# A change to a kernel

A Trainium2 kernel in Tile. Each change is traced through the code before it is run; then its result is given, and at the end why.

## The reference

~~~python
import jax, jax.numpy as jnp
from jax import lax
import numpy as np
D_MODEL = 2048
BATCH = 1
SEQ = 1024
DEPTH = 1
DEC_BATCH = 1
DEC_SEQ = 256
PAST_LEN = 128
HEAD_DIM = 128
N_HEADS_A = 8
N_KV_A = 2
N_HEADS_B = 8
D_A = N_HEADS_A * HEAD_DIM
D_KV_A = N_KV_A * HEAD_DIM
D_B = N_HEADS_B * HEAD_DIM
D_MIX = D_A + D_B
D_IN = D_A + 2 * D_KV_A + D_A + 4 * D_B
N_META = 16
GRID_W = 64
WIN_R_MAX = 8
WIN_C = 16
Q_BLOCK = 128
ROPE_THETA = 10000.0
EPS = 1e-6
kernel_name = "hymba_gqa_natten_encoder"
def rms_norm(x, w):
    xf = x.astype(jnp.float32)
    y = xf * lax.rsqrt(jnp.mean(xf * xf, axis=-1, keepdims=True) + EPS)
    return (y * w.astype(jnp.float32)).astype(x.dtype)
def split_points():
    sizes = [D_A, D_KV_A, D_KV_A, D_A, D_B, D_B, D_B, D_B]
    pts, acc = [], 0
    for s in sizes[:-1]:
        acc += s
        pts.append(acc)
    return pts
def axial_rope_tables(n_tok):
    t = jnp.arange(n_tok, dtype=jnp.int32)
    row = jnp.concatenate([jnp.full((N_META,), -1, jnp.int32), t // GRID_W]).astype(jnp.float32)
    col = jnp.concatenate([jnp.arange(N_META, dtype=jnp.int32), t % GRID_W]).astype(jnp.float32)
    half = HEAD_DIM // 2
    inv_freq = ROPE_THETA ** (-jnp.arange(0, half, 2, dtype=jnp.float32) / half)
    ang_r = row[:, None] * inv_freq[None, :]
    ang_c = col[:, None] * inv_freq[None, :]
    return (jnp.cos(ang_r), jnp.sin(ang_r), jnp.cos(ang_c), jnp.sin(ang_c))
def _rotate(x, cos, sin):
    x1, x2 = jnp.split(x, 2, axis=-1)
    c = cos[None, :, None, :]
    s = sin[None, :, None, :]
    return jnp.concatenate([x1 * c - x2 * s, x1 * s + x2 * c], axis=-1)
def apply_axial_rope(x, tabs):
    cr, sr, cc, sc = tabs
    xr, xc = jnp.split(x.astype(jnp.float32), 2, axis=-1)
    return jnp.concatenate([_rotate(xr, cr, sr), _rotate(xc, cc, sc)], axis=-1).astype(x.dtype)
def global_gqa(q, k, v):
    B, N = q.shape[0], q.shape[1]
    G = N_HEADS_A // N_KV_A
    scale = HEAD_DIM ** -0.5
    def attend(qb):
        L = qb.shape[1]
        qg = qb.reshape(B, L, N_KV_A, G, HEAD_DIM)
        s = jnp.einsum('blkgd,bskd->bkgls', qg, k).astype(jnp.float32) * scale
        p = jax.nn.softmax(s, axis=-1).astype(v.dtype)
        o = jnp.einsum('bkgls,bskd->blkgd', p, v)
        return o.reshape(B, L, D_A)
    o_meta = attend(q[:, :N_META])
    S = N - N_META
    nb = S // Q_BLOCK
    q_blocks = q[:, N_META:].reshape(B, nb, Q_BLOCK, N_HEADS_A, HEAD_DIM).transpose(1, 0, 2, 3, 4)
    o_real = lax.map(attend, q_blocks)
    o_real = o_real.transpose(1, 0, 2, 3).reshape(B, S, D_A)
    return jnp.concatenate([o_meta, o_real], axis=1)
def neighbourhood_tables(n_tok):
    rows = n_tok // GRID_W
    kr = min(WIN_R_MAX, rows)
    t = jnp.arange(n_tok, dtype=jnp.int32)
    r = t // GRID_W
    c = t % GRID_W
    r0 = jnp.clip(r - kr // 2, 0, rows - kr)
    c0 = jnp.clip(c - WIN_C // 2, 0, GRID_W - WIN_C)
    kr_idx = r0[:, None] + jnp.arange(kr, dtype=jnp.int32)[None, :]
    kc_idx = c0[:, None] + jnp.arange(WIN_C, dtype=jnp.int32)[None, :]
    key_idx = (kr_idx[:, :, None] * GRID_W + kc_idx[:, None, :]).reshape(n_tok, kr * WIN_C)
    off_r = kr_idx - r[:, None] + (WIN_R_MAX - 1)
    off_c = kc_idx - c[:, None] + (WIN_C - 1)
    bias_idx = (off_r[:, :, None] * (2 * WIN_C - 1) + off_c[:, None, :]).reshape(n_tok, kr * WIN_C)
    return key_idx, bias_idx
def neighbourhood_attention(q, k, v, rpb):
    B, N, H, Dh = q.shape
    S = N - N_META
    key_idx, bias_idx = neighbourhood_tables(S)
    W = key_idx.shape[1]
    rpb_flat = rpb.reshape(H, -1).astype(jnp.float32)
    scale = Dh ** -0.5
    qm, km, vm = q[:, :N_META], k[:, :N_META], v[:, :N_META]
    kx, vx = k[:, N_META:], v[:, N_META:]
    sm = jnp.einsum('bqhd,bkhd->bhqk', qm, km).astype(jnp.float32) * scale
    o_meta = jnp.einsum('bhqk,bkhd->bqhd', jax.nn.softmax(sm, axis=-1).astype(v.dtype), vm)
    def attend(args):
        qb, kidx, bidx = args
        kg = kx[:, kidx]
        vg = vx[:, kidx]
        s_win = jnp.einsum('bqhd,bqwhd->bhqw', qb, kg).astype(jnp.float32) * scale + rpb_flat[:, bidx][None]
        s_meta = jnp.einsum('bqhd,bkhd->bhqk', qb, km).astype(jnp.float32) * scale
        p = jax.nn.softmax(jnp.concatenate([s_meta, s_win], axis=-1), axis=-1).astype(v.dtype)
        return (jnp.einsum('bhqk,bkhd->bqhd', p[..., :N_META], vm)
                + jnp.einsum('bhqw,bqwhd->bqhd', p[..., N_META:], vg))
    nb = S // Q_BLOCK
    q_blocks = q[:, N_META:].reshape(B, nb, Q_BLOCK, H, Dh).transpose(1, 0, 2, 3, 4)
    o_real = lax.map(attend, (q_blocks, key_idx.reshape(nb, Q_BLOCK, W), bias_idx.reshape(nb, Q_BLOCK, W)))
    o_real = o_real.transpose(1, 0, 2, 3, 4).reshape(B, S, H * Dh)
    return jnp.concatenate([o_meta.reshape(B, N_META, H * Dh), o_real], axis=1)
def encoder_layer(h, norm_w, w_in, q_norm_a, k_norm_a, q_norm_b, k_norm_b, rpb, w_out, rope_tabs):
    B, N, _ = h.shape
    u = rms_norm(h, norm_w) @ w_in.astype(h.dtype)
    qa, ka, va, za, qb, kb, vb, zb = jnp.split(u, split_points(), axis=-1)
    qa = apply_axial_rope(rms_norm(qa.reshape(B, N, N_HEADS_A, HEAD_DIM), q_norm_a), rope_tabs)
    ka = apply_axial_rope(rms_norm(ka.reshape(B, N, N_KV_A, HEAD_DIM), k_norm_a), rope_tabs)
    va = va.reshape(B, N, N_KV_A, HEAD_DIM)
    ya = global_gqa(qa, ka, va) * jax.nn.silu(za)
    qb = rms_norm(qb.reshape(B, N, N_HEADS_B, HEAD_DIM), q_norm_b)
    kb = rms_norm(kb.reshape(B, N, N_HEADS_B, HEAD_DIM), k_norm_b)
    vb = vb.reshape(B, N, N_HEADS_B, HEAD_DIM)
    yb = neighbourhood_attention(qb, kb, vb, rpb) * jax.nn.silu(zb)
    y = jnp.concatenate([ya, yb], axis=-1) @ w_out.astype(h.dtype)
    return h + y
def setup_inputs(seed: int = 0) -> dict:
    key = jax.random.key(seed)
    ks = jax.random.split(key, 12)
    f32 = jnp.float32
    return {
        "x_prompt": jax.random.normal(ks[0], (BATCH, SEQ, D_MODEL), f32),
        "x_sample": jax.random.normal(ks[1], (DEC_BATCH, DEC_SEQ, D_MODEL), f32),
        "meta_tokens": jax.random.normal(ks[2], (N_META, D_MODEL), f32),
        "norm_w": 1.0 + 0.02 * jax.random.normal(ks[3], (DEPTH, D_MODEL), f32),
        "w_in": jax.random.normal(ks[4], (DEPTH, D_MODEL, D_IN), f32) * D_MODEL ** -0.5,
        "q_norm_a": 1.0 + 0.02 * jax.random.normal(ks[5], (DEPTH, HEAD_DIM), f32),
        "k_norm_a": 1.0 + 0.02 * jax.random.normal(ks[6], (DEPTH, HEAD_DIM), f32),
        "q_norm_b": 1.0 + 0.02 * jax.random.normal(ks[7], (DEPTH, HEAD_DIM), f32),
        "k_norm_b": 1.0 + 0.02 * jax.random.normal(ks[8], (DEPTH, HEAD_DIM), f32),
        "rpb": 0.1 * jax.random.normal(ks[9], (DEPTH, N_HEADS_B, 2 * WIN_R_MAX - 1, 2 * WIN_C - 1), f32),
        "w_out": jax.random.normal(ks[10], (DEPTH, D_MIX, D_MODEL), f32) * D_MIX ** -0.5,
    }
def reference(x_prompt, x_sample, meta_tokens, norm_w, w_in, q_norm_a, k_norm_a, q_norm_b, k_norm_b, rpb, w_out):
    def encode(x):
        B, S, _ = x.shape
        meta = jnp.broadcast_to(meta_tokens.astype(x.dtype)[None], (B, N_META, D_MODEL))
        h = jnp.concatenate([meta, x], axis=1)
        tabs = axial_rope_tables(S)
        for l in range(DEPTH):
            h = encoder_layer(h, norm_w[l], w_in[l], q_norm_a[l], k_norm_a[l],
                              q_norm_b[l], k_norm_b[l], rpb[l], w_out[l], tabs)
        return h[:, N_META:]
    y_prompt = encode(x_prompt)
    y_sample = encode(x_sample)
    return (y_prompt, y_sample)
_drawn_inputs = setup_inputs
def setup_inputs(seed=0):
    import zlib
    import numpy as np
    out = dict(_drawn_inputs(seed))
    spreads = {}
    factors = {'norm_w': 8.0,
     'q_norm_a': 8.0,
     'k_norm_a': 8.0,
     'q_norm_b': 8.0,
     'k_norm_b': 8.0,
     'rpb': 8.0}
    for name, (base, spread) in spreads.items():
        noise = np.random.default_rng([zlib.crc32(name.encode()), seed]).standard_normal(out[name].shape)
        drawn = base * np.exp(spread * noise) if base else spread * noise
        out[name] = __import__('jax').numpy.asarray(drawn.astype(out[name].dtype))
    for name, factor in factors.items():
        out[name] = (out[name] * factor).astype(out[name].dtype)
    return out
~~~

## The kernel

This version passes the check below. Parts that the changes do not touch are left out, as marked.

~~~python
from contextlib import ExitStack
import numpy as np
import concourse.bacc as bacc
import concourse.bass as bass
import concourse.bass_isa as bass_isa
import concourse.tile as tile
from concourse import mybir
from concourse.bass_utils import run_bass_kernel_spmd
from concourse.masks import make_identity
F32 = mybir.dt.float32
F32R = mybir.dt.float32r
BF16 = mybir.dt.bfloat16
# ... lines 13 to 32 left out
NH = 8
# ... lines 34 to 42 left out
WCH = 4
LAG = 6
TH = (NP + NS) // 2
NT = TH // P
FB = 512
FH = DM // 2
QA, KA, VA, ZA, QB_, KB, VB, ZB = 0, 8, 10, 12, 20, 28, 36, 44
AGAIN = {KA, VA, ZA} | {a + h for a in (QB_, KB, VB, ZB) for h in range(4, 8)}
class Kern:
    def __init__(self, tc, io):
        self.tc, self.nc, self.io = tc, tc.nc, io
    def split(self, hi, lo, full):
        nc = self.nc
        self.hi = nc.scalar.copy(hi, full).ins
        return nc.vector.tensor_tensor(out=lo, in0=full, in1=hi.bitcast(F32), op=ALU.subtract).ins
# ... lines 58 to 113 left out
    def square_x2(self, kt, rs):
        nc, n = self.nc, T2 // 2
        rb = self.scale2[0]
        for i, r in enumerate(rs):
            c = rb[:, n * i:n * i + n]
            with self.tc.issue_after(self.lasthi):
                nc.scalar.activation(c if kt == 0 else r, r, AF.Square, scale=DM ** -0.5)
            if kt:
                with self.tc.issue_after(self.lastsplit):
# ... lines 123 to 125 left out
    def load_all_x(self):
        nc = self.nc
        for kt in range(KT):
# ... lines 129 to 133 left out
            for h, l in ((ta[:, 0], ta[:, 1]), (tb[:, :NT2], tb[:, NX - NT2:])):
                r, n = l.bitcast(F32), l.shape[1]
                with self.tc.issue_after(self.early):
# ... lines 137 to 152 left out
    def strips(self, jobs, getx):
        nc, tc = self.nc, self.tc
        out = [[pool.tile([P, 512], F32, tag=tag, name="pp") for pool, tag in pools] for _, _, pools in jobs]
        for c in range(KT // WCH):
            ws = []
            for j, (s, _, _) in enumerate(jobs):
                wp = self.w if j < 2 else self.w1
                with tc.high_priority(offset=self.woff):
                    w = self.raw.tile([P, WCH, P], F32, tag="raw", name="wr")
                    cuts = ((0, 1), (1, WCH)) if self.projected == 3 and c == 0 and not self.second else ((0, WCH),)
                    for i, e in cuts:
                        self.lastw = nc.sync.dma_start(w[:, i:e], self.io["w_in"][s][:, c * WCH + i:c * WCH + e, :]).ins
                    wh = wp.tile([P, WCH, P], F32R, tag="wh", name="wh")
                    wl = wp.tile([P, WCH, P], F32R, tag="wl", name="wl")
                    if self.second and s not in AGAIN:
                        nc.sync.dma_start(wl[:].bitcast(F32), self.wld[s][:, c * WCH:(c + 1) * WCH, :])
                        nc.scalar.copy(wh[:], w[:])
                    else:
                        for i, e in cuts:
                            self.lastsplit = self.split(wh[:, i:e], wl[:, i:e], w[:, i:e])
                            self.lasthi = self.hi
                ws.append((wh, wl))
                if not self.second and s not in AGAIN:
                    nc.sync.dma_start(self.wld[s][:, c * WCH:(c + 1) * WCH, :], wl[:].bitcast(F32))
            for b in range(len(jobs[0][1])):
                for k in range(WCH):
# ... lines 179 to 181 left out
                    for (wh, wl), ps, (_, blocks, _) in zip(ws, out, jobs):
                        p, n = ps[b], blocks[b][1]
                        nc.tensor.matmul(p[:, :n], wh[:, k, :], xh[:, :n], start=first, stop=False)
                        nc.tensor.matmul(p[:, :n], wh[:, k, :], xl[:, :n], start=False, stop=False)
                        nc.tensor.matmul(p[:, :n], wl[:, k, :], xh[:, :n], start=False, stop=last)
        return out
    def qk_evac(self, ps, o, n, wc, rope, segs, full=None):
# ... lines 189 to 337 left out
        ps = self.sp.tile([P, 2, QB], F32, tag="sp", name="sp")
        ps = ps[:].rearrange("p a b -> p (a b)")
# ... lines 340 to 413 left out
    def bias_table(self, h, name, shape):
        tab = self.tab.tile([P, *shape], F32, tag="bt", name=name)
        with self.tc.issue_after(self.lastw):
# ... lines 417 to 450 left out
    def project(self, *parts):
        if not self.second:
            self.projected += len(parts)
            if self.projected > 18:
                next(self.sums, None)
# ... lines 456 to 458 left out
            if 0 <= kt < KT:
                with self.tc.issue_after(self.lastw):
# ... lines 461 to 466 left out
    def w_sums(self):
# ... lines 468 to 470 left out
        for k in range(8):
            for o in range(0, FH, FB):
# ... lines 473 to 477 left out
                yield
                with self.tc.issue_after(self.lastsplit):
# ... lines 480 to 485 left out
                yield
    def chunk1(self):
# ... lines 488 to 510 left out
                return kf, km.rearrange("p c m -> p (c m)")
            return s, [B0], evac
        def qb_strip(s, h, wc):
            q = self.s.tile([P, 2, QB], F32, tag="S", name="qs")
            q = q[:].rearrange("p a b -> p (a b)")
            def evac(ps):
                o, n = BQ
                self.qk_evac(ps[0], o, n, wc, None, [], q[:, :n])
                nc.sync.dma_start(self.qfd[h][:], q[:, NS:n])
                return q[:, :NS]
            return s, [BQ], evac
        def k_strip(s, g, wc, rope):
            kt_ = self.k.tile([P, 2, T1], F32R, tag="k1", name="kc1")
            def evac(ps):
                self.qk_evac(ps[0], 0, T1, wc, (ct, st) if rope else None, [(0, T1, kt_[:, 0, :], kt_[:, 1, :])])
                nc.sync.dma_start(self.kd[g][:], kt_[:, :, NS:].bitcast(F32))
                return kt_, self.copy_km(kt_[:, :, PM:])
            return s, [B0], evac
        def v_strip(s, g):
            loc = g > 1
            vs = self.v.tile([P, 2 if loc else 4, P], F32 if loc else F32R, tag="v0", name="vs")
            vm = self.v.tile([NMETA, 2, P], F32R, tag="vm1", name="vm")
            def evac(ps):
                vt = self.v_rows(ps[0], *B0)
                self.split(vm[:, 0:1, :], vm[:, 1:2, :], self.v_turn(vt, [PM], NMETA))
                if loc:
                    nc.scalar.copy(vs[:], self.v_turn(vt, [0, P]))
                else:
                    self.split(vs[:, :2, :], vs[:, 2:, :], self.v_turn(vt, [0, P]))
                self.rows_out(vt[:, NS:PM], C1P, self.vn[g], 0)
                for i, j in enumerate((0, 1, 0)):
                    nc.sync.dma_start(self.vmd[g][NMETA * i:NMETA * (i + 1)], vm[:, j, :].bitcast(F32))
                return vs, self.load_vm(g)
            return s, [B0], evac
        def q_strip(s, h, wc, rope):
            q = self.s.tile([P, 2, QB], F32R, tag="S", name="qs")
            def evac(ps):
                o, n = BQ
                qp = [self.ev.tile([P, C1P], F32R, tag="ev", name="qp") for _ in range(2)]
                self.qk_evac(ps[0], o, n, wc, (ct[:, o:o + n], st[:, o:o + n]) if rope else None,
                             [(0, NS, q[:, 0, :], q[:, 1, :]), (NS, C1P, qp[0][:], qp[1][:])])
                for i in range(2):
                    nc.sync.dma_start(self.qd[h][:, i, :], qp[i][:].bitcast(F32))
                return q
            return s, [BQ], evac
        def z_strip(s, h):
            z = self.mx.tile([P, QB], F32, tag="mx", name="zs")
            def evac(ps):
                zp = self.ev.tile([P, C1P], F32, tag="ev", name="zp")
                self.z_evac(ps[0], *BQ, [(0, NS, z[:]), (NS, C1P, zp[:])])
                nc.sync.dma_start(self.zd[h][:, :C1P], zp[:])
                return z
            return s, [BQ], evac
        def run(h, q, z, k, v, vm, tab):
            k, km = k
            ydst = self.yd[h // 8][:, NP // P:, h % 8, :]
            if tab is not None:
                self.attend_sample(q, z[:], k, km, v, vm[:], tab, ydst)
                return
            keys = [(k[:, 0, P * j:P * j + P], k[:, 1, P * j:P * j + P]) for j in range(2)]
            self.attend(q, z[:], keys, km, [(v[:, j, :], v[:, 2 + j, :]) for j in range(2)], vm[:], ydst)
        pr = self.project
        kw, qw, kwb, qwb = (self.nqkw[:, i:i + 1] for i in (1, 0, 3, 2))
        for g in range(2):
            if g == 0:
                self.consts = [(self.qkw[:], io["qkw"]), (ct, io["ropec"][:, :T1]), (st, io["ropes"][:, :T1])]
                k, (v, vm), z = pr(k_strip(KA, 0, kw, True), v_strip(VA, 0), z_strip(ZA, 0))
                self.woff = 300
            else:
                k, = pr(k_strip(KA + g, g, kw, True))
                (v, vm), = pr(v_strip(VA + g, g))
            for h in range(4 * g, 4 * g + 4):
                if h:
                    z, = pr(z_strip(ZA + h, h))
                q, = pr(q_strip(QA + h, h, qw, True))
                run(h, q, z, k, v, vm, None)
        for h in range(8):
            kj, qj = kb_strip(KB + h, 2 + h, kwb), qb_strip(QB_ + h, 8 + h, qwb)
            k, = pr(kj)
            vj, zj = v_strip(VB + h, 2 + h), z_strip(ZB + h, 8 + h)
# ... lines 591 to 600 stand in the diff
        self.second = True
        self.xs = {}
        self.rb, self.eb = self.scale2
        rope = self.tab.tile([P, 2, T2], F32, tag="bt", name="rope2")
        ct, st = rope[:, 0, :], rope[:, 1, :]
        self.consts = [(ct, io["ropec"][:, T1:]), (st, io["ropes"][:, T1:])]
        self.load_all_x()
        BL = [(0, NB), (NB, T2 - NB)]
        def k_first(g):
            t = self.k.tile([P, 2 * NP + 2 * NMETA], F32R, tag="k1", name="kf", align_bytes=ALIGN)
            k, m = (x.rearrange("p (i n) -> p i n", i=2) for x in (t[:, :2 * NP], t[:, 2 * NP:]))
            nc.sync.dma_start(k[:, :, :C1P].bitcast(F32), self.kd[g][:, :, :C1P])
            nc.sync.dma_start(m.bitcast(F32), self.kd[g][:, :, C1P:])
            return k, self.copy_km(m)
        def k_strip(s, g, wc, rope):
            k, km = k_first(g)
            def evac(ps):
                for p, (o, n) in zip(ps, BL):
                    rp = (ct[:, o:o + n], st[:, o:o + n]) if rope else None
                    self.qk_evac(p, o, n, wc, rp, [(0, n, k[:, 0, C1P + o:C1P + o + n], k[:, 1, C1P + o:C1P + o + n])])
                return k, km
            return s, BL, evac
        def v_rows_of(s, g):
            def evac(ps):
                for p, (o, n) in zip(ps, BL):
                    self.rows_out(self.v_rows(p, o, n), n, self.vn[g], C1P + o)
            return s, BL, evac
        def v_tiles(g):
            h, l = (self.v.tile([P, 8, P], F32R, tag=f"v{i}", name="va", align_bytes=ALIGN) for i in range(2))
            nc.sync.dma_start(l[:].bitcast(F32), self.vn[g][:].rearrange("(t p) d -> p t d", p=P))
            nc.scalar.copy(h[:], l[:].bitcast(F32))
            nc.vector.tensor_tensor(out=l[:], in0=l[:].bitcast(F32), in1=h[:].bitcast(F32), op=ALU.subtract)
            return [(h[:, j, :], l[:, j, :]) for j in range(8)], self.load_vm(g)
        def v_windows(h):
            v = []
            for i in range(2):
                t = self.v.tile([P, 8, P], F32, tag=f"v{i}", name="vw", align_bytes=ALIGN)
                for j in range(2):
                    o = 32 * WIN0[2 * i + j]
                    nc.sync.dma_start(t[:, 4 * j:4 * j + 4, :], self.vn[2 + h][:].rearrange("(t p) d -> p t d", t=4)[o:o + P])
                    v.append(t[:, 4 * j:4 * j + 4, :])
            return v, self.load_vm(2 + h)
        def q_strip(s, h, wc, rope):
            q = self.q.tile([P, 2, NP], F32R, tag="q", name="q", align_bytes=ALIGN)
            nc.sync.dma_start(q[:, :, :C1P].bitcast(F32), self.qd[h][:])
            def evac(ps):
                for p, (o, n) in zip(ps, BL):
                    rp = (ct[:, o:o + n], st[:, o:o + n]) if rope else None
                    self.qk_evac(p, o, n, wc, rp, [(0, n, q[:, 0, C1P + o:C1P + o + n], q[:, 1, C1P + o:C1P + o + n])])
                return q
            return s, BL, evac
        def z_strip(s, h):
            z = self.z.tile([P, NP], F32, tag="z", name="z")
            nc.sync.dma_start(z[:, :C1P], self.zd[h][:, :C1P])
            def evac(ps):
                for p, (o, n) in zip(ps, BL):
                    self.z_evac(p, o, n, [(0, n, z[:, C1P + o:C1P + o + n])])
                return z
            return s, BL, evac
        def qk_late(s, wc, dst):
            def evac(ps):
                for p, (o, n) in zip(ps, BL):
                    self.qk_evac(p, o, n, wc, None, [(0, n, dst[:, o:o + n], None)])
            return s, BL, evac
        def z_late(s, dst):
            def evac(ps):
                for p, (o, n) in zip(ps, BL):
                    zt = self.ev.tile([P, n], F32, tag="ev", name="zt")
                    self.z_evac(p, o, n, [(0, n, zt[:])])
                    nc.sync.dma_start(dst[:, C1P + o:C1P + o + n], zt[:])
            return s, BL, evac
        def k_load(g):
            k = self.k.tile([P, NP + NMETA], F32, tag="k1", name="kfull", align_bytes=ALIGN)
            nc.sync.dma_start(k[:, :C1P], self.kfd[g][:, :C1P])
            nc.sync.dma_start(k[:, C1P:NP], self.k2d[g][:])
            nc.sync.dma_start(k[:, NP:], self.kfd[g][:, C1P:])
            km = self.k.tile([P, 8, NMETA], F32R, tag="km", name="km")[:, :7]
            full = [k[:, NP:].unsqueeze(1).to_broadcast([P, n, NMETA]) for n in (4, 3)]
            nc.scalar.copy(km[:, :4], full[0])
            nc.vector.tensor_tensor(out=km[:, 4:], in0=full[1], in1=km[:, :3].bitcast(F32), op=ALU.subtract)
            return k, km.rearrange("p c m -> p (c m)")
        def q_load(h):
            qf = self.qf.tile([P, NP], F32, tag="qf", name="qfull")
            nc.sync.dma_start(qf[:, :C1P], self.qfd[h][:])
            nc.sync.dma_start(qf[:, C1P:], self.q2d[h][:])
            q = self.q.tile([P, 2, NP], F32R, tag="q", name="q", align_bytes=ALIGN)
            self.split(q[:, 0, :], q[:, 1, :], qf[:])
            return q, qf
        def z_load(h):
            z = self.z.tile([P, NP], F32, tag="z", name="z")
            nc.sync.dma_start(z[:], self.zd[h][:])
            return z
        def strips_of(t):
            return t.rearrange("p (g r) -> p g r", g=4)
        def run_block(h, b, q, z, k, v, tab):
            k, km = k
            v, vm = v
            if tab is not None:
                c = slice(64 * b, 64 * b + 64)
                q, qf = q
                self.attend_strip(q, qf, strips_of(z[:])[:, :, c], k, km, v[b], vm[:], tab, b,
                                  self.yd[1][:, b // 2:NP // P:2, h - 8, 64 * (b % 2):64 * (b % 2) + 64])
                return
            c = slice(QB * b, QB * b + QB)
            keys = [(k[:, 0, o:o + P], k[:, 1, o:o + P]) for o in range(0, NP, P)]
            self.attend(q[:, :, c], z[:, c], keys, km, v, vm[:], self.yd[0][:, 2 * b:2 * b + 2, h, :])
        def run(h, q, z, k, v, tab):
            for b in range(4):
                run_block(h, b, q, z, k, v, tab)
        def local_blocks():
            def load(h):
                k, v = k_load(2 + h), v_windows(h)
                tab, q, z = self.bias_table(h, "bt", (3, 384)), q_load(8 + h), z_load(8 + h)
                return q, z, k, v, tab
            tiles = load(0)
            for h in range(NH):
                for b in range(4):
                    run_block(8 + h, b, *tiles)
                    if b == 3 and h + 1 < NH:
                        tiles = load(h + 1)
                    yield
        pr = self.project
        kw, qw, kwb, qwb = (self.nqkw[:, i:i + 1] for i in (1, 0, 3, 2))
        late = []
        for h in range(NH):
            late += [v_rows_of(VB + h, 2 + h), qk_late(KB + h, kwb, self.k2d[2 + h]), qk_late(QB_ + h, qwb, self.q2d[8 + h]),
                     z_late(ZB + h, self.zd[8 + h])]
        def fill(n):
            for _ in range(min(n, len(late))):
                pr(late.pop(0))
        for g in range(2):
            if g == 0:
                k, _ = pr(k_strip(KA, 0, kw, True), v_rows_of(VA, 0))
            else:
                k, = pr(k_strip(KA + g, g, kw, True))
                pr(v_rows_of(VA + g, g))
            v = v_tiles(g)
            for h in range(4 * g, 4 * g + 4):
                z, = pr(z_strip(ZA + h, h) + (((self.sp, "sp"),) if h == 0 else ()))
                q, = pr(q_strip(QA + h, h, qw, True))
                run(h, q, z, k, v, None)
                fill(FILL)
        self.blocks = local_blocks()
# ... lines 744 to 750 stand in the diff
        cur = self.nc.cur_bb.bb.instructions
        last = {}
        for n, i in enumerate(cur):
            if n >= traced and i.engine in last:
                self.tc.add_manual_dep(i, last[i.engine], mybir.DependencyInfo(
                    mybir.DependencyClass.NoSync, mybir.DependencyReason.DATA), reason="in_order")
            last[i.engine] = i.name
        return len(cur)
    def y_load(self, p, t):
        def half(i, h):
            r = self.yr.tile([P, 8, P], F32, tag="yr", name="yr")
            self.nc.sync.dma_start(r[:], self.yd[i][:, NT * h + t])
            return r[:]
        if p in (1, 2):
            los = [self.w.tile([P, WCH, P], F32R, tag="wl", name="yl") for _ in range(2)]
            for i, l in enumerate(los):
                self.lasty = self.nc.sync.dma_start(l[:].bitcast(F32), self.yd[p - 1][:, t, WCH * i:WCH * i + WCH]).ins
            return los
        return [half(*x) for x in {7: [(0, 0), (0, 1)], 5: [(0, 1), (1, 1)], 6: [(0, 0)], 3: [(1, 0)], 4: [(1, 1)]}[p]]
    def y_operand(self, p, t, r):
        nc = self.nc
        if p in (1, 2):
            his, los, full = [], r, [l[:].bitcast(F32) for l in r]
            for l, f in zip(los, full):
                his.append(self.w.tile([P, WCH, P], F32R, tag="wh", name="yh"))
                self.split(his[-1][:], l[:], f)
            return his, los
        if p == 4:
            v = r[0]
        elif p == 7:
            v = r[0]
            nc.vector.tensor_tensor(out=v, in0=v, in1=r[1], op=ALU.subtract)
        else:
            v = self.ysum[t][:]
            a, b, op = {5: (r[0], r[-1], ALU.add), 6: (v, r[0], ALU.subtract), 3: (r[0], v, ALU.subtract)}[p]
            nc.vector.tensor_tensor(out=v, in0=a, in1=b, op=op)
        his, los = [], []
        for i in range(2):
            his.append(self.w.tile([P, WCH, P], F32R, tag="wh", name="yh"))
            los.append(self.w.tile([P, WCH, P], F32R, tag="wl", name="yl"))
            self.split(his[i][:], los[i][:], v[:, WCH * i:WCH * i + WCH])
        return his, los
    def w_load(self, p, j):
        b, k = divmod(j, 8)
        src = {1: (0, 0), 2: (8, 0), 3: (8, FH)}.get(p)
        r = self.xb.tile([P, FB], F32, tag="xb", name="ww", align_bytes=ALIGN)[:]
        if src is None:
            self.nc.sync.dma_start(r, self.td[p][:, k, FB * b:FB * b + FB])
        else:
            self.nc.sync.dma_start(r, self.io["w_out"][:, src[0] + k, src[1] + FB * b:][:, :FB])
        return r
    def w_operand(self, r):
        w = self.x.tile([P, 2, FB], F32R, tag="xa", name="wm", align_bytes=ALIGN)
        self.split(w[:, 0, :], w[:, 1, :], r)
        return w
    def x_load(self, p, t, b):
        if p not in (2, 7, 3, 4):
            return None
        o = self.ob.tile([P, FB], F32, tag="o", name="o")
        c, h = {2: (0, 0), 7: (1, 1), 3: (1, 0), 4: (0, 1)}[p]
        self.nc.sync.dma_start(o[:], self.io["xr"][:, NT * h + t, FH * c + FB * b:][:, :FB])
        return o
    def products(self, ws, y):
        nc = self.nc
        ps = self.pq.tile([P, FB], F32, tag="pq", name="pq")
        for k in range(8):
            wh, wl = ws[k][:, 0, :], ws[k][:, 1, :]
# ... lines 818 to 824 stand in the diff
        def add(out, a, b, op=ALU.add):
            nc.vector.tensor_tensor(out=out, in0=a, in1=b, op=op)
        if p == 1:
            self.U[i] = (self.us if i < 8 else self.raw).tile([P, FB], F32, tag="u" if i < 8 else "raw", name="u")
            nc.scalar.copy(self.U[i][:], ps)
            return None
        if p == 5:
            self.V[i] = self.vs.tile([P, FB], F32, tag="v", name="v")
            nc.scalar.copy(self.V[i][:], ps)
            return None
        u = self.U[i][:]
        if p == 6:
            add(u, ps, u)
            add(self.V[i][:], self.V[i][:], u)
            return None
        if p in (2, 4):
            add(o[:], o[:], u)
            add(o[:], o[:], ps, ALU.add if p == 2 else ALU.subtract)
            return o
        add(o[:], o[:], self.V[i][:])
        add(o[:], ps, o[:])
        if p == 7:
            add(u, ps, u)
        return o
    def store(self, o, p, t, b):
        c, h = {2: (0, 0), 7: (1, 1), 3: (1, 0), 4: (0, 1)}[p]
        self.nc.sync.dma_start(self.io["y"][:, NT * h + t, FH * c + FB * b:][:, :FB], o[:])
    def outproj(self, end_attention):
        self.U, self.V = {}, {}
        order = (1, 2, 5, 6, 7, 3, 4)
        N = 2 * NT * len(order)
        def step(n):
            q, r = divmod(n, 2 * NT)
            return order[q], *divmod(r, 2)
        def tile_of(m):
            return order[m // NT], m % NT
        M = NT * len(order)
        yr, ys, wr, ws, x, out = {}, {}, {}, {}, {}, {}
        def load_y(m):
            if m < M and m not in yr:
                yr[m] = self.y_load(*tile_of(m))
        def make_y(m):
            if m < M:
                load_y(m)
                ys[m] = self.y_operand(*tile_of(m), yr.pop(m))
        def load_w(q, j):
            if q < len(order):
                wr[q, j] = self.w_load(order[q], j)
        def make_w(q, j):
            if q < len(order):
                ws[q, j] = self.w_operand(wr.pop((q, j)))
        load_y(0)
        for j in range(16):
            if j == 12:
                load_y(1)
            load_w(0, j)
        make_y(0)
        for j in range(16):
            make_w(0, j)
        traced = None
        for n in range(N):
            p, t, b = step(n)
            q, m = n // (2 * NT), n // 2
            if n == 2 * NT - 1:
                for _ in self.blocks:
                    pass
            if n == 2 * NT:
                end_attention()
                traced = len(self.nc.cur_bb.bb.instructions)
            if n - 2 in out:
                self.store(out.pop(n - 2), *step(n - 2))
            last = t == NT - 1
            if NT - 3 <= t < NT - 1:
                with self.tc.issue_after(self.lasty):
                    for j in range(4):
                        load_w(q + 1, 8 * (t - NT + 3) + 4 * b + j)
            if q:
                for i in (n, n + 1, n + 2):
                    if i < N and i not in x:
                        x[i] = self.x_load(*step(i))
            direct = m + 1 < 2 * NT
            if direct:
                (load_y, make_y)[b](m + 1)
            elif m + 2 < M:
                load_y(m + 2)
            if b == 0 and not direct:
                make_y(m + 1)
            ps = self.products([ws[q, 8 * b + k] for k in range(8)], ys[m])
            if last:
                for k in range(8):
                    make_w(q + 1, 8 * b + k)
# ... lines 916 to 923 stand in the diff
            self.store(out[n], *step(n))
    def build(self):
        tc, nc, io = self.tc, self.nc, self.io
        self.woff = 300
        nc.scalar.preload_act_table_set("natural_log_exp_and_others")
        with tc.tile_pool(name="dr", bufs=1, space=DRAM) as dp, tc.tile_pool(name="const", bufs=1) as cp, \
                tc.tile_pool(name="raw", bufs=3) as self.raw, tc.tile_pool(name="w", bufs=4) as self.w:
            self.kd = [dp.tile([P, 2, NMETA + C1P], F32, name=f"kd{g}") for g in range(2)]
            self.kfd = [dp.tile([P, NMETA + C1P], F32, name=f"kfd{g}") for g in range(10)]
            self.vn = [dp.tile([NP, P], F32, name=f"vn{g}") for g in range(10)]
            self.vmd = [dp.tile([M3, P], F32, name=f"vmd{g}") for g in range(10)]
            self.qd = [dp.tile([P, 2, C1P], F32, name=f"qd{h}") for h in range(8)]
            self.qfd = [dp.tile([P, C1P], F32, name=f"qfd{h}") for h in range(16)]
            self.zd = [dp.tile([P, NP], F32, name=f"zd{h}") for h in range(16)]
            self.k2d = [dp.tile([P, T2], F32, name=f"k2d{g}") for g in range(10)]
            self.q2d = [dp.tile([P, T2], F32, name=f"q2d{h}") for h in range(16)]
            self.yd = [dp.tile([P, 2 * NT, 8, P], F32, name=f"yd{i}") for i in range(2)]
            self.x2d = [dp.tile([P, T2], F32, name=f"x2d{k}") for k in range(KT)]
            self.wld = [dp.tile([P, KT, P], F32, name=f"wld{c}") for c in range(52)]
            self.td = {p: dp.tile([P, 8, FH], F32, name=f"td{p}") for p in (5, 6, 7, 4)}
            self.ident = cp.tile([P, P], F32, name="ident")
            make_identity(nc, self.ident)
            self.nw = cp.tile([P, KT], F32, name="nw")
            self.nqkw = cp.tile([P, 4], F32, name="nqkw")
            self.qkw = cp.tile([P, 4], F32, name="qkw")
            with ExitStack() as ps, ExitStack() as es_y:
                def pool(stack, name, bufs, **kw):
                    setattr(self, name, stack.enter_context(tc.tile_pool(name=name, bufs=bufs, **kw)))
                for name, bufs in (("sp", 2), ("op", 1), ("tp", 1)):
                    pool(ps, name, bufs, space=PSUM)
                es_pp, es_one, es_x, es_attn, es_proj, es_late = (ExitStack() for _ in range(6))
                kw = {"reuse_waits": "tile"}
                pool(ps, "pad", 1, side="right")
                self.pad.tile([P, 24], F32, name="pad")
                pool(es_one, "one2", 1, side="right")
                pool(es_pp, "pp", 4, space=PSUM)
                pool(ps, "mt", 1)
                self.meta_tiles()
                work = (("s", 5), ("ph", 2), ("sm", 2), ("mx", 2), ("t", 6))
                raw = self.raw
                with ExitStack() as es_1:
                    pool(es_1, "x", 16, side="right")
                    for name, bufs in (("raw", 5), ("tab", 1), ("k", 1), ("v", 1), *work, ("y", 2), ("one", 1), ("ev", 9), ("xr", 10), ("w1", 2)):
                        pool(es_1, name, bufs)
                    self.chunk1()
                self.raw = raw
                pool(es_x, "x", 16, side="right", **kw)
                pool(es_x, "xb", 16, side="right", **kw)
                pool(es_proj, "ev", 8, side="right", **kw)
                for name, bufs in (("k", 1), ("v", 1), ("tab", 1), ("q", 1), ("z", 1), *work, ("y", 1), ("qf", 1)):
                    pool(es_attn, name, bufs, **kw)
                self.chunk2()
                es_proj.close()
                es_pp.close()
                pool(es_y, "pq", 4, space=PSUM, **kw)
                pool(es_late, "us", 8, side="right", **kw)
                def end_attention():
                    es_attn.close()
                    for name, bufs in (("yr", 4), ("ysp", 1), ("vs", 2 * NT), ("ob", 5)):
                        pool(es_y, name, bufs, **kw)
                    self.ysum = [self.ysp.tile([P, 8, P], F32, tag=f"ys{k}", name="ysum") for k in range(NT)]
                self.outproj(end_attention)
                es_late.close()
                es_x.close()
                es_one.close()
def _grid(rows):
    g, c, r, b = np.meshgrid(np.arange(rows // 4), np.arange(8), np.arange(4), np.arange(8), indexing="ij")
    r, c = (4 * g + r).reshape(-1), (8 * c + b).reshape(-1)
    return r * 64 + c, r, c
def _constants():
    half = 64
    inv = (np.float32(10000.0) ** (-np.arange(0, half, 2, dtype=np.float32) / np.float32(half))).astype(np.float32)
    (_, rs, cs), (_, rp, cp) = _grid(NS // 64), _grid(NP // 64)
    rows = np.concatenate([rs, rp[:C1P], np.full(NMETA, -1), rp[C1P:]]).astype(np.float32)
    cols = np.concatenate([cs, cp[:C1P], np.arange(NMETA), cp[C1P:]]).astype(np.float32)
    ar = inv[:, None] * rows[None, :]
    ac = inv[:, None] * cols[None, :]
    c = np.concatenate([np.cos(ar), np.cos(ar), np.cos(ac), np.cos(ac)]).astype(np.float32)
    s = np.concatenate([-np.sin(ar), np.sin(ar), -np.sin(ac), np.sin(ac)]).astype(np.float32)
    return {"ropec": c, "ropes": s}
def _bias(rpb):
# ... lines 1005 to 1012 left out
    return np.where(ok, rpb[:, dr, dc], np.float32(NEG)).reshape(NH, P, 3, 384)
def _bias_sample(rpb):
# ... lines 1015 to 1021 left out
    return np.where(ok, rpb[:, dr, dc], np.float32(NEG)).reshape(NH, P, 2 * HALF)
# ... lines 1023 to 1029 left out
def kernel(x_prompt, x_sample, meta_tokens, norm_w, w_in, q_norm_a, k_norm_a, q_norm_b, k_norm_b, rpb, w_out):
# ... lines 1031 to 1036 left out
    ins = {
# ... lines 1038 to 1044 left out
    outs = {"y": (P, 2 * NT, DM)}
    nc = bacc.Bacc("TRN2", target_bir_lowering=False, num_devices=1, dynamic_dma_scratch_size=4096)
    io = {k: nc.dram_tensor(f"in_{k}", v.shape, mybir.dt.from_np(v.dtype), kind="ExternalInput").ap() for k, v in ins.items()}
# ... lines 1048 to 1050 left out
    r = run_bass_kernel_spmd(nc, [{f"in_{k}": v for k, v in ins.items()}], core_ids=[0])
# ... lines 1052 to 1055 left out
~~~

## The check

Each version is built for the chip and then run in the instruction-level simulator with its race detector on. The run must end, and the outputs must be finite and agree with the reference within bounds. A version can fail by a data race, a semaphore race, a deadlock, NaN or inf, wrong values, a read of memory that it has not written, or a refusal by the build. The simulator fills memory that was never written with NaN and refuses most reads of bytes that still belong to an earlier tile. Tile gives a tile its slot at its first write; tiles of one tag take their slots in the order in which the code first writes them, while other ready work may be reordered; a deadlock over slots is found when the kernel is built.

## Change 1, to the kernel above

~~~diff
--- before.py
+++ after.py
@@ -591,10 +591,10 @@
             if h < 7:
                 q, = pr(qj)
                 (v, vm), = pr(vj)
+                z, = pr(zj)
             else:
                 (v, vm), = pr(vj)
-                q, = pr(qj)
-            z, = pr(zj)
+                q, z = pr(qj, zj)
             run(8 + h, q, z, k, v, vm, self.bias_table(h, "bs", (2 * HALF,))[:])
     def chunk2(self):
         nc, io = self.nc, self.io
@@ -744,7 +744,7 @@
         n, done = len(late), 0
         for i in range(n):
             fill(1)
-            while done < 4 * (NH - 1) and done * n < 4 * (NH - 1) * (i + 1):
+            while done < 4 * (NH - 1) and done * n < 4 * (NH - 1) * (i + 1 + max(0, i + 5 - n) / 3):
                 next(self.blocks)
                 done += 1
     def in_order(self, traced):
@@ -818,7 +818,7 @@
             yh, yl = (a[k // WCH][:, k % WCH, :] for a in y)
             nc.tensor.matmul(ps[:], yh, wh, start=k == 0, stop=False)
             nc.tensor.matmul(ps[:], yh, wl, start=False, stop=False)
-            nc.tensor.matmul(ps[:], yl, wh, start=False, stop=k == 7)
+            self.lastmm = nc.tensor.matmul(ps[:], yl, wh, start=False, stop=k == 7).ins
         return ps[:]
     def out_sums(self, p, i, ps, o):
         nc = self.nc
@@ -916,8 +916,9 @@
             o = self.out_sums(p, 2 * t + b, ps, x.pop(n, None))
             if o:
                 out[n] = o
-            if 2 < n < 2 * NT:
-                next(self.blocks, None)
+            if n < 2 * NT:
+                with self.tc.issue_after(self.lastmm):
+                    next(self.blocks, None)
             if traced:
                 traced = self.in_order(traced)
         for n in sorted(out):
~~~

### Trace

1. The diff, hunk by hunk.
 - Hunk 1 (`chunk1`): for local head 7, `q` and `z` are projected by one call, `q, z = pr(qj, zj)`. For heads 0 to 6 the `z` call only moves into the branch. It touches `pp` banks, tags `wh`, `wl`, `raw`, `S`, `mx`, and the counters `projected` and `sums`.
 - Hunk 2 (end of `chunk2`): the pacing bound of `next(self.blocks)` gains `max(0, i + 5 - n) / 3`. It touches the trace order of the late strips against the loads of `k2d`, `q2d`, `vn`, `zd`.
 - Hunk 3 (`products`): the last matmul's instruction is kept as `self.lastmm`.
 - Hunk 4 (`outproj`): blocks are advanced for every `n < 2 * NT`, under `issue_after(self.lastmm)`, where before it was `2 < n < 2 * NT`.

2. Hunk 1, operands and slots. Both jobs have blocks `[BQ]`, so the loop `for b in range(len(jobs[0][1]))` has one trip and both use the same columns. The first call of `chunk1` already runs three jobs, and `strips` gives jobs 0 and 1 `self.w`. Per chunk two `wh` and two `wl` tiles are taken of 4 slots each, and two `raw` tiles of 5. Two of the 4 `pp` banks are open, each with its own accumulation group started by `start=first`, so neither clears the other's bits. The q evacuation returns `q[:, :NS]` and z's returns `z`, which is what `run` receives. The body of `project` is partly left out, but its multi-part return is used by `k, (v, vm), z = pr(...)`. Nothing here breaks.

3. Hunk 1, counters. Does one call fewer starve `self.sums`? Parts for the global heads are 3 + 7 + 10 = 20, and the local ones add 32, giving 52. Calls with `projected > 18` were 19..52, that is 34; now 50 jumps to 52, so 33. `w_sums` yields twice per `(k, o)`, 8 × 2 × 2 = 32 times, and the 32nd `next` reaches the last yield, past the last sums. 33 is enough.
 The formula for `kt` is left out. If it depends on `projected`, the value 51 is skipped. The sums beginning after 18 suggests 16 trips from 3 to 18, but the printed lines do not decide it, and the verdict does not rest on it.

4. Hunk 2, what each `next` traces. `local_blocks` starts with `tiles = load(0)`, then runs block 0 and yields at `next` 1. At `b == 3` it runs the block and then does `tiles = load(h + 1)` before the yield. So `next` 4 holds `load(1)`, `next` 8 holds `load(2)`, and `next` 28 (h = 6, b = 3) holds `load(7)`.
 `load(7)` reads `vn[9]`, `k2d[9]`, `q2d[15]` and, by `z_load(15)`, `nc.sync.dma_start(z[:], self.zd[h][:])`, all NP columns of `zd[15]`.

5. Who writes these? `late` holds 32 entries, four per head in the order `v_rows_of`, `qk_late` for k, `qk_late` for q, `z_late`. Entry 31, the last, is `z_late(ZB + 7, self.zd[15])`, which writes `dst[:, C1P + o:C1P + o + n]`. The only other write of `zd[15]` is in `chunk1`'s `z_strip`, `self.zd[h][:, :C1P]`. So `load(7)` must be traced after all 32 pops, that is in iteration i = n - 1, after `fill(1)`.

6. The old bound. `done * n < 28 * (i + 1)`. At i = n - 2 the target is 28 - 28/n. `FILL` is left out; for n up to 28 (at least one pop of the earlier `fill(FILL)` calls per head gives n of 24 or less) 28/n is at least 1, so `done` stops at 27 or less and `next` 28 waits for i = n - 1. This is the margin of the passing code, and it is exactly one iteration.

7. The new bound, by hand, with E = `max(0, i + 5 - n) / 3`:
 - i = 0 (n above 5): E = 0, unchanged.
 - i = n - 5: E = 0.
 - i = n - 4: E = 1/3, bound 28 × (n - 3 + 1/3).
 - i = n - 3: E = 2/3, bound 28 × (n - 2 + 2/3), i.e. target 28 - 37.3/n. For n = 24 this is 26.4, so `done` = 27; for n = 16, 25.7, so 26. `next` 28 is not reached.
 - i = n - 2: E = 3/3 = 1.0 exactly, bound 28 × (n - 1 + 1) = 28n. With `done` = 27, `27 * n < 28 * n` is true, and `27 < 28` too, so `next` 28 runs and `done` becomes 28.
 - i = n - 1: `fill(1)` pops entry 31; the while loop does nothing.
 This holds for any n of at least 2, whatever `FILL` is.

8. Consequence. At i = n - 2, 31 of 32 late strips have been traced. `next` 28 traces `load(7)`, and `z_load(15)` reads columns `C1P:NP` of `zd[15]`, which no traced instruction has written. Could Tile reorder the later write in front? Its dependencies come from trace order, so the `z_late` store, traced after, is a write after that read and must wait for it. Could the columns hold other data? `zd` tiles are separately named DRAM tiles in the `bufs=1` pool `dr`; no printed line writes `zd[15]` there. The bytes are the simulator's NaN fill. Entries 28 to 30 (`vn[9]`, `k2d[9]`, `q2d[15]`) are popped in time, so only `z` is affected.
 If the run went on, `z` of head 7 goes into `attend_strip` for blocks 28 to 31 and so into `yd[1]` and `y`.

9. Correction to be tested: does an earlier head's load also come too soon? `load(6)` sits in `next` 24 and needs 28 pops, i ≥ n - 5. At i = n - 6 the bound is 28 × (n - 5), as before, so nothing changed there. The fault is only `load(7)`.

10. Hunks 3 and 4. `self.lastmm` is set in `products`, called before the new `with` in the same trip, so the name exists. Its edge goes from later TensorE instructions to an earlier one, so the edges alone close no cycle. TH = 640, NT = 5, `2 * NT` = 10. Four blocks remain after 28, now at n = 0..3 rather than 3..6; no `load` is left in them, since `h + 1 < NH` is false at head 7. The first read of `yd[1]`, `load_y(5)` at n = 8, still follows all of them. The flush at n = 9 finds nothing.

11. Weighing. The read of `zd[15][:, C1P:]` ahead of its store is fixed by trace order and happens on every schedule. It comes in `chunk2`, before any output is formed. The symptom is NaN, but the first fault met is the read of DRAM that nothing has written. The forecast is a failure by a read of unwritten memory, with NaN downstream as the other name it could get.

Verdict before the run: it reads memory that it has not written, or goes out of bounds (chance of passing: 3 in 100).

### Result

The version produced NaN or inf.

~~~text
NonfiniteError: zd15_138 has 100352 nan elements, 76.5625%
~~~

## Trying a fix

Steps 7 and 8 found it: `zd15` is `zd[15]`, and 100352 NaN elements over 128 partitions are 784 of 1024 columns (76.5625%), the unwritten `C1P:NP`. This repair holds `next` 28 until i = n - 1; capping `done` preserves the earlier pacing up to 27.

~~~diff
--- before.py
+++ after.py
@@ -745,5 +745,5 @@
         for i in range(n):
             fill(1)
-            while done < 4 * (NH - 1) and done * n < 4 * (NH - 1) * (i + 1 + max(0, i + 5 - n) / 3):
+            while done < 4 * (NH - 1) - (i < n - 1) and done * n < 4 * (NH - 1) * (i + 1 + max(0, i + 5 - n) / 3):
                 next(self.blocks)
                 done += 1
~~~

At i = n - 2 the cap stops `done` at 27; at i = n - 1, `fill(1)` traces the last `z_late` before `next` 28 traces `load(7)`. The total stays 28, so four blocks remain for n = 0 to 3, before `load_y(5)`. The build already succeeded with the merged call and the new edges. What remains is a fault later in `outproj` that the NaN hid, or a slot order altered by the shifted block; both look unlikely. Chance of passing: 90 in 100.

The patched version passed the check.

The run confirms the order: with `done` held at 27, the read of `zd[15]` follows its store, so the patch cures the fault; the patched version was not run on a chip. It gives up the change's early trace of block 3 of head 6, which shares `next` 28 with `load(7)`. A separate `yield` before `tiles = load(h + 1)` could free that block, with the counts adjusted. The merged call and the new edges passed together with the patch.

## Why change 1 failed

The deciding rule is Tile's, not a line of the code: it takes dependencies from trace order, so a load is ordered behind only the stores traced before it, and `load(7)` must be traced after the last `late` entry.

The passing kernel's bound, 28 × (i + 1), protected this by leaving the 28th `next` to i = n - 1, after the last `fill(1)`.

A chip would be harmed too (not run): head 7 would be gated with whatever that DRAM held.

The trace in hindsight. The forecast named the right fault; the check reported it as NaN, the other name that step 11 allowed, but found it in `zd15` itself and not downstream. Steps 7 and 8 decided it and hold. Step 3 left the `kt` formula open and guessed from "beginning after 18"; the patched version keeps the paired `pr(qj, zj)` and passes, so skipping the value 51 does no harm that the check sees. Step 7 did not need the unprinted `FILL`; step 6 used it only for n of 24 or less. Step 10's early blocks also stay in the patched version.

To carry over. When a pacing formula that interleaves a generator with pending writes is sped up, evaluate it at every trip where the bound grows, the next-to-last among them, and list which loads each `next` that comes earlier traces before their last store.
